# A change to a kernel

A Trainium2 kernel in raw Bass. Each change is traced through the code before it is run; then its result is given, and at the end why.

## The inputs

From the reference program:

~~~python
D_MODEL = 2048
BATCH = 1
SEQ = 256
DEPTH = 2
A_WIDTH = D_MODEL // 2
B_WIDTH = D_MODEL - A_WIDTH
A_GROUPS = 8
A_GROUP_DIM = A_WIDTH // A_GROUPS
CHUNK = 128
CONV_WIDTH = 3
ATTN_HEAD_DIM = 128
ATTN_HEADS = D_MODEL // ATTN_HEAD_DIM
DILATED_BRANCHES = ((128, 1), (512, 4), (2048, 16))
ATTN_BLOCK = 128
ROPE_THETA = 10000.0
FFN_DIM = 4 * D_MODEL
N_EVEN = (DEPTH + 1) // 2
N_ODD = DEPTH // 2
RMS_EPS = 1e-6
LN_EPS = 1e-5
ROPE_DIM = 64
Q_BLOCK = 128
NORM_EPS = 1e-6
NEG_INF = -1e30
DA_HEADS = 4
DA_QK_DIM = 64
DA_V_DIM = 128
DA_WIDTH = DA_HEADS * DA_V_DIM
DA_SUBLN_EPS = 1e-5
SW_HEADS = 16
SW_KV_HEADS = 2
SW_HEAD_DIM = 64
SW_WINDOW = 128
SW_WIDTH = SW_HEADS * SW_HEAD_DIM
SW_KV_WIDTH = SW_KV_HEADS * SW_HEAD_DIM
MLA_HEADS = 4
MLA_NOPE_DIM = 128
MLA_ROPE_DIM = 64
MLA_V_DIM = 128
MLA_Q_RANK = 512
MLA_KV_RANK = 512
MLA_WIDTH = MLA_HEADS * MLA_V_DIM
D_MIX = DA_WIDTH + SW_WIDTH + MLA_WIDTH
D_IN = 5952
_drawn_inputs = setup_inputs
def setup_inputs(seed=0):
    out = dict(first_inputs(seed))
    for name, value in second_inputs(seed + 1).items():
        if name != "x":
            out[name + "_2"] = value
    return out
def setup_inputs(seed=0):
    import zlib
    import numpy as np
    out = dict(_drawn_inputs(seed))
    spreads = {}
    factors = {'pre_norm_w_2': 3.189,
     'post_norm_w_2': 4.845,
     'diff_lambda_q1_2': 3.382,
     'diff_lambda_k1_2': 3.653,
     'diff_lambda_q2_2': 8.0,
     'diff_lambda_k2_2': 4.761,
     'diff_subln_w_2': 8.0,
     'sink_logits_2': 7.836,
     'mla_q_norm_w_2': 8.0,
     'mla_kv_norm_w_2': 8.0}
    for name, (base, spread) in spreads.items():
        noise = np.random.default_rng([zlib.crc32(name.encode()), seed]).standard_normal(out[name].shape)
        drawn = base * np.exp(spread * noise) if base else spread * noise
        out[name] = jnp.asarray(drawn.astype(out[name].dtype))
    for name, factor in factors.items():
        out[name] = (out[name] * factor).astype(out[name].dtype)
    return out
~~~

## The kernel

This version passes the check below. Parts that the changes do not touch are left out, as marked.

~~~python
import math
import numpy as np
import concourse.bass as bass
from concourse import mybir
from contextlib import ExitStack
F32 = mybir.dt.float32
F32R = mybir.dt.float32r
I32 = mybir.dt.int32
ACT = mybir.ActivationFunctionType
ALU = mybir.AluOpType
AXIS_X = mybir.AxisListType.X
P = 128
TOKENS = 256
TB = TOKENS // P
D = 2048
KB = D // P
UNITS = 16
LAYERS = 2
A_BLOCKS = 8
HEADS = 16
FFN_QUARTERS = 4
DA_HEADS, SW_BLOCKS, MLA_HEADS = 4, 8, 4
N_MIX0 = 5 * A_BLOCKS
N_OUT = KB
N_MLP = FFN_QUARTERS * 2 * KB
N_QKV = 3 * HEADS
N_DA = 4 * DA_HEADS
N_KV = 4
N_SW = 2 * SW_BLOCKS
N_LATENT = 8
N_MLA = 2 * MLA_HEADS
N_LAYER2 = N_DA + N_KV + N_SW + N_LATENT + N_MLA + N_OUT
C_MIX0 = 0
C_OUT0 = C_MIX0 + N_MIX0
C_MLP0 = C_OUT0 + N_OUT
C_QKV = C_MLP0 + N_MLP
C_OUT1 = C_QKV + N_QKV
C_MLP1 = C_OUT1 + N_OUT
C_LAYER2 = C_MLP1 + N_MLP
CHUNKS = C_LAYER2 + LAYERS * N_LAYER2
SECTIONS = (C_MLP0, C_QKV, C_MLP1, C_LAYER2, C_LAYER2 + N_LAYER2)
AHEAD = 3
LOADED = CHUNKS + AHEAD
NORM_EPS = 1e-6
LN_EPS = 1e-5
# ... lines 46 to 51 stand in the diff
COLS = 3 * P
NORMS = 6
G_PRE = 0
G_POST = G_PRE + NORMS * KB
CONV = G_POST + NORMS * KB
Q_NORM = CONV + 3 * A_BLOCKS
KV_NORM = Q_NORM + LAYERS * LATENT
SUBLN = KV_NORM + LAYERS * LATENT
SINK = SUBLN + LAYERS
INV_FREQ = SINK + LAYERS * 16
SIGN = INV_FREQ + 1
LAM_INIT = SIGN + 1
N_COLS = LAM_INIT + 2 * LAYERS
def squares_pre(n):
    return 2 * KB * n
def squares_post(n):
    return 2 * KB * n + KB
def build(nc, stream, x_t, columns, lambdas, w_spatial, b_spatial, positions, tables, out):
    ctx = ExitStack()
    with ctx:
        def sb(name, shape, dt=F32):
            return ctx.enter_context(nc.sbuf_tensor(name, shape, dt))
        sems = {}
        def sem(name):
            if name not in sems:
                sems[name] = ctx.enter_context(nc.semaphore(name))
            return sems[name]
        with nc.sbuf_tensor("raw", [P, 4, UNITS * P], F32) as raw:
# ... lines 80 to 83 left out
        with nc.sbuf_tensor("x_squares", [P, KB, TOKENS], F32) as x_squares:
            pass
        inner = sb("inner", [P, KB, 2, TOKENS], F32R)
        h = sb("h", [P, KB, TOKENS])
        with nc.sbuf_tensor("branch", [P, KB, TOKENS], F32) as branch:
            pass
        with nc.sbuf_tensor("latent", [P, 2 * LATENT, 2, TOKENS], F32R) as latent:
            pass
        sb("branch_or_latent", [P, KB, TOKENS])
        a_v = branch[:, 0:8, :].rearrange("p a b -> p (a b)").rearrange("p (n f) -> p n f", n=TB)
        spatial = branch[:, 8:12, :].rearrange("p a b -> p (a b)").rearrange("p (g t) -> p g t", g=A_BLOCKS)
        bias_s = branch[:, 12:16, :].rearrange("p a b -> p (a b)").rearrange("p (g t) -> p g t", g=A_BLOCKS)
        col = sb("col", [P, N_COLS])
        consts = sb("consts", [P, 2 * P + 3 * COLS + 2 * TOKENS])
        ident = consts[:, 0:P]
        ones = consts[:, P:2 * P]
        mask_dil = consts[:, 2 * P:2 * P + COLS]
        mask_causal = consts[:, 2 * P + COLS:2 * P + 2 * COLS]
        mask_window = consts[:, 2 * P + 2 * COLS:2 * P + 3 * COLS]
        rope1 = consts[:, 2 * P + 3 * COLS:].rearrange("p (a t) -> p a t", a=2)
        rope_q = rope1
        rope2 = sb("rope2", [P, 2, TOKENS])
        rope_s = sb("rope_s", [P, 2, TOKENS])
        y = sb("y", [P, 2, TOKENS])
        scaled = sb("scaled", [P, 2, TOKENS])
        source = sb("source", [P, 2, TOKENS])
        sq = sb("sq", [P, 2, TOKENS])
# ... lines 111 to 116 stand in the diff
        swapped = sb("swapped", [P, TOKENS])
        turned = sb("turned", [P, TOKENS])
        q_t = sb("q_t", [P, TOKENS])
        k_t = sb("k_t", [P, TOKENS])
        v_t = sb("v_t", [P, TOKENS])
        v_nat = sb("v_nat", [P, TB, P])
        kw_t = sb("kw_t", [P, TOKENS])
        vw_nat = sb("vw_nat", [P, TB, P])
        kr_t = sb("kr_t", [P, TOKENS])
        qr_t = kw_t
        gate = sb("gate", [P, TOKENS])
        tanh_g = sb("tanh_g", [P, TOKENS])
        normed = source[:, 1, :]
        prob = sb("prob", [P, 2, COLS])
        prob_t = sb("prob_t", [P, 2, COLS])
        conv_in = prob[:, 0, 0:TOKENS + 2]
        bn = prob[:, 1, 0:TB * 12].rearrange("p (n k f) -> p n k f", n=TB, k=2)
        lam_vectors = prob_t[:, :, 0:256]
        small = sb("small", [P, 74])
        minus_half = sb("minus_half", [P, TB])
        def neg_max(bank, t=None):
            return small[:, 2 * bank:2 * bank + 2] if t is None else small[:, 2 * bank + t:2 * bank + t + 1]
        def denom(bank, t=None):
            return small[:, 4 + 2 * bank:6 + 2 * bank] if t is None else small[:, 4 + 2 * bank + t:5 + 2 * bank + t]
        def inverse(bank, t=None):
            return small[:, 8 + 2 * bank:10 + 2 * bank] if t is None else small[:, 8 + 2 * bank + t:9 + 2 * bank + t]
# ... lines 143 to 151 left out
        score = [psum_bank(f"score{i}") for i in range(2)]
        head_out = psum_bank("head_out")
        extra = psum_bank("extra")
# ... lines 155 to 173 left out
        def _(sp):
# ... lines 175 to 194 left out
            for m, c in enumerate(SECTIONS):
# ... lines 196 to 213 left out
            for part in range(4):
                b = part * KB // 4
                sp.wait_ge(sem("h_ready"), KB * (NORMS - 1) + b + KB // 4)
# ... lines 217 to 219 left out
        def _(pe):
# ... lines 221 to 251 left out
            def product_last(c, s, x, m):
# ... lines 253 to 264 left out
                pe.wait_ge(sem("square_added"), squares_post(m) + KB - 1)
                column_sums(sum_sq[:, :], True, False)
# ... lines 267 to 287 left out
            def product_early(c, split0, late, order=None, hooks=None):
                order = order or list(range(KB))
                early = KB - late
                first_of[0] = order[0]
                for s in range(3):
                    pe.wait_ge(high_ready, c + s + 1)
                    pe.wait_ge(summed, c + s - 3)
                    for i, kt in enumerate(order[:early]):
# ... lines 296 to 298 left out
                            pe.wait_ge(sem("inner_ready"), split0 + i + 1)
                        high_unit(s, kt, inner)
                for s in range(3):
                    pe.wait_ge(low_ready, c + s + 1)
                    for kt in order[:early]:
                        low_unit(s, kt, inner, False)
                    for i, kt in enumerate(order[early:]):
                        if s == 0:
                            pe.wait_ge(sem("inner_ready"), split0 + early + i + 1)
                        high_unit(s, kt, inner)
                    for kt in order[early:]:
                        mm = low_unit(s, kt, inner, kt == order[-1])
                    mm.then_inc(product_done, 1)
            def column_sums(part, first, last):
                for n in range(TB):
                    mm = nc.tensor.matmul(extra[:, TOKENS + n:TOKENS + n + 1], part[:, n * P:(n + 1) * P],
                                          ones[:, 0:1], start=(first and n == 0), stop=last, skip_group_check=True)
                return mm
            def sum_over_features(part, done):
                column_sums(part, True, True).then_inc(sem(done), 1)
            def spread(r):
                pe.wait_ge(sem("root_ready"), r + 1)
                for n in range(TB):
                    mm = nc.tensor.matmul(extra[:, n * P:(n + 1) * P], root_of[:, n:n + 1].to_broadcast([P, P]), ident,
                                          start=True, stop=True, skip_group_check=True)
                mm.then_inc(sem("spread_done"), 1)
# ... lines 325 to 331 stand in the diff
                spread(r)
            def scores(u, bank, pairs, q_ready):
                q_ready()
                pe.wait_ge(sem("prob_t_ready"), at(u - 1))
                for (lo, hi, t0) in ((0, P, 0), (P, COLS, P)):
                    for i, (q, k) in enumerate(pairs):
                        mm = nc.tensor.matmul(score[bank][:, lo:hi], q[:, t0:t0 + P], k[:, 0:hi - lo],
                                              start=(i == 0), stop=(i == len(pairs) - 1))
                mm.then_inc(sem("scores_done"), 1)
            def turn_prob(u, bank, count=1):
                pe.wait_ge(sem("prob_ready"), u + count)
                for lo, to in ((0, 0), (P, P), (2 * P, 2 * P)):
                    mm = nc.tensor.transpose(score[bank][:, to:to + P], prob[:, bank, lo:lo + P], ident)
                mm.then_inc(sem("prob_turned"), count)
            def turn_value(v, o):
                pe.wait_ge(sem("v_scaled"), v + 1)
                pe.wait_ge(sem("out_read"), at(o))
                for n in range(TB):
                    mm = nc.tensor.transpose(head_out[:, TOKENS + n * P:TOKENS + (n + 1) * P],
                                             v_t[:, n * P:(n + 1) * P], ident)
                mm.then_inc(sem("v_turned"), 1)
            def weigh(u, bank, values, o, v=None, part=(0, P), count=1, last=True):
                pe.wait_ge(sem("prob_t_ready"), u + count)
                if v is not None:
                    pe.wait_ge(sem("v_ready"), v + 1)
                pe.wait_ge(sem("out_read"), at(o))
# ... lines 358 to 368 left out
            def out_section(c0, split0, late, m, order=None, hooks=None):
                product_early(c0, split0, late, order, hooks)
# ... lines 371 to 375 left out
            def mlp_section(c0, split0, n, r, m):
                def quarter(q, first, last):
# ... lines 378 to 387 left out
                    with pe.Fori(1, KB // 4 - int(last)) as i:
                        for s in range(4):
                            product(c + 4 * i + s, s, inner)
                    if last:
# ... lines 392 to 407 left out
            def stat_of_input():
                pe.wait_ge(sem("tables_landed"), 16)
                pe.wait_ge(sem("square_added"), KB)
                column_sums(sum_sq[:, :], True, False)
                column_sums(turned[:, :], False, True).then_inc(sem("stat_done"), 1)
# ... lines 413 to 486 left out
            for l in range(LAYERS):
# ... lines 488 to 496 left out
                def diff_stat(hd):
                    pe.wait_ge(sem("head_squared"), DA_HEADS * l + hd + 1)
                    pe.wait_ge(sem("scale_ready"), 5 + 7 * l + hd)
                    sum_over_features(head_sq, "stat_done")
# ... lines 501 to 561 left out
                def latent_stat(i):
                    pe.wait_ge(sem("latent_squared"), 2 * LATENT * l + i + 1)
                    pe.wait_ge(sem("scale_ready"), 9 + 7 * l + i // LATENT)
                    for n in range(TB):
                        mm = nc.tensor.matmul(extra[:, TOKENS + n:TOKENS + n + 1], latent_sq[:, i % 2, n * P:(n + 1) * P],
# ... lines 567 to 615 left out
                    if hd > 1:
                        hooks[9] = lambda: mla_weigh(hd - 2)
                    product(c + 2 * hd, (2 * hd) % 4, xs, hooks=hooks)
                    if hd == 0:
                        spread(r0 + 6)
                    latent_products(c + 2 * hd + 1, (2 * hd + 1) % 4, hd)
                    if hd:
                        mla_turns(hd - 1)
                hd = MLA_HEADS - 1
                out_section(c + N_MLA, 160 + KB * l, 2, 4 + l, hooks={
                    9: lambda: mla_weigh(hd - 1), 14: lambda: mla_scores(hd), 34: lambda: mla_turns(hd),
                    41: lambda: mla_weigh(hd)})
            stat_post(NORMS - 1, 23)
        @block.scalar
        def _(act):
            def high(c, s, units=UNITS):
                act.wait_ge(landed[s], (c - s) * 4 + 16)
                nc.scalar.activation(w_high[:, s, 0:units * P], raw[:, s, 0:units * P], ACT.Copy)\
                    .then_inc(high_ready, 1)
            def ahead(c, s, units=UNITS):
                high(c + AHEAD, (s + AHEAD) % 4, units)
            def square(src, k, s, ready):
                ready()
                act.wait_ge(sem("square_added"), at(k - 1))
                nc.scalar.activation(sq[:, s % 2, :], src, ACT.Square).then_inc(sem("squared"), 1)
# ... lines 641 to 651 stand in the diff
                nc.scalar.activation(dyn(branch, b), dyn(branch, b), ACT.Copy, scale=column(G_POST + KB * m + b))\
                    .then_inc(sem("gained"), 1)
            def out_section(c0, m, more=True):
                def one(i, s):
                    c = c0 + 4 * i + s
                    if more or not isinstance(i, int) or not s:
                        ahead(c, s)
                    square(dyn(branch, 4 * i + s), squares_post(m) + 4 * i + s, s,
                           lambda: act.wait_ge(summed, c + 1))
                    gain(m, 4 * i + s)
                def last(b, s):
                    if more:
                        ahead(c0 + b, s)
                    square(acc[s][:, 0:TOKENS], squares_post(m) + b, s,
                           lambda: act.wait_ge(product_done, c0 + b + 1))
                    nc.scalar.activation(branch[:, b, :], acc[s][:, 0:TOKENS], ACT.Copy,
                                         scale=column(G_POST + KB * m + b)).then_inc(sem("gained"), 1)
                with act.Fori(0, KB // 4 - 1) as i:
                    for s in range(4):
                        one(i, s)
                for s in range(3):
                    one(KB // 4 - 1, s)
                last(KB - 1, 3)
            def split_high(src, b, s):
                act.wait_ge(sem("source_ready"), src + 1)
                nc.scalar.activation(dyn2(inner, b, 0), source[:, s, :], ACT.Copy).then_inc(sem("inner_high"), 1)
            def mlp_section(c0, src0, m, after_first=None):
                def quarter(q, first, last):
# ... lines 680 to 690 left out
                    def one(i, s):
# ... lines 692 to 694 left out
                        if last:
                            square(dyn(branch, b), squares_post(m) + b, s,
# ... lines 697 to 700 left out
                    with act.Fori(0, KB // 4 - int(last)) as i:
                        for s in range(4):
                            one(i, s)
                    if last:
                        for s in range(3):
                            one(KB // 4 - 1, s)
                        square(branch[:, KB - 1, :], squares_post(m) + KB - 1, 3,
# ... lines 708 to 715 left out
            def swap(rot, c, s, half, to=swapped, free=None):
# ... lines 717 to 719 left out
            def exchange(src, half, to=swapped):
                for a in range(0, P, half):
                    b = a + half if (a // half) % 2 == 0 else a - half
                    cp = nc.scalar.activation(to[a:a + half, :], src[b:b + half, :], ACT.Copy)
                cp.then_inc(sem("swapped_ready"), 1)
            def exp_scores(u, bank, sink=None):
                act.wait_ge(sem("negmax_ready"), u + 1)
                for t, (lo, hi) in enumerate(((0, P), (P, COLS))):
# ... lines 728 to 732 left out
            def copy_prob(u, bank, count=1):
                act.wait_ge(sem("prob_turned"), u + count)
                nc.scalar.activation(prob_t[:, bank, :], score[bank][:, 0:COLS], ACT.Copy)\
                    .then_inc(sem("prob_t_ready"), count)
            def copy_value(v, to):
                act.wait_ge(sem("v_turned"), v + 1)
                nc.scalar.activation(to[:, :, :], head_out[:, TOKENS:].rearrange("p (n f) -> p n f", n=TB), ACT.Copy)\
                    .then_inc(sem("v_ready"), 1)
            act.wait_ge(sem("half_set"), 1)
            nc.scalar.activation(sq[:, 0, 0:TB], minus_half[:, :], ACT.Copy)
            act.wait_ge(sem("columns_landed"), 16)
            half = UNITS * P // 2
            for b in range(KB):
# ... lines 746 to 748 left out
                if b == 3:
                    act.wait_ge(sem("first_landed"), 16)
                    nc.scalar.activation(w_high[:, 0, 0:half], raw[:, 0, 0:half], ACT.Copy).then_inc(sem("first_high"), 1)
                if b == 7:
                    act.wait_ge(landed[0], 16)
                    nc.scalar.activation(w_high[:, 0, half:], raw[:, 0, half:], ACT.Copy).then_inc(high_ready, 1)
            high(1, 1)
            high(2, 2)
            for part in range(2):
                k = part * KB // 2
                nc.scalar.activation(x_squares[:, k:k + KB // 2, :], h[:, k:k + KB // 2, :], ACT.Square)\
                    .then_inc(sem("squared"), KB // 2)
            def copy_av(j):
                act.wait_ge(sem("av_turned"), j + 1)
                nc.scalar.activation(a_v[:, :, j * P:(j + 1) * P],
                                     head_out[:, 0:TOKENS].rearrange("p (n f) -> p n f", n=TB), ACT.Copy)\
                    .then_inc(sem("av_copied"), 1)
            def gelu_av(j):
                act.wait_ge(sem("av_scaled"), j + 1)
                act.wait_ge(sem("av_turned"), at(j - 1))
                nc.scalar.activation((q_t, k_t)[j % 2][:, :], scaled[:, j % 2, :], ACT.Gelu_apprx_tanh)\
# ... lines 770 to 778 left out
            def gating(j, first):
                c = A_BLOCKS + 4 * j
                for s in range(4):
                    if first and s == 0:
                        copy_av(A_BLOCKS - 1)
                    if s == 3:
                        act.wait_ge(sem("au_scaled"), j + 1)
                        act.wait_ge(sem("source_ready"), at(2 * j))
                        nc.scalar.activation(k_t[:, :], scaled[:, 1, :], ACT.Gelu_apprx_tanh)\
# ... lines 788 to 806 left out
            def head_high(hd):
                act.wait_ge(sem("head_done"), hd + 1)
                nc.scalar.activation(dyn2(inner, hd, 0), head_out[:, 0:TOKENS], ACT.Copy)\
# ... lines 810 to 839 left out
            for l in range(LAYERS):
# ... lines 841 to 843 left out
                def gate_tanh(g):
                    act.wait_ge(sem("gate_scaled"), gate0 + g + 1)
                    nc.scalar.activation(tanh_g[:, :], scaled[:, 1, :], ACT.Tanh, scale=0.5)\
                        .then_inc(sem("tanh_ready"), 1)
                def diff_square(hd):
                    act.wait_ge(sem("head_done"), done0 + hd + 1)
                    nc.scalar.activation(head_sq[:, :], head_out[:, 0:TOKENS], ACT.Square)\
# ... lines 851 to 909 left out
                for i in range(N_LATENT):
# ... lines 911 to 914 left out
                    nc.scalar.activation(latent[:, i, 0, :], scaled[:, i % 2, :], ACT.Copy,
                                         scale=latent_gain(l, i)).then_inc(sem("latent_high"), 1)
                    if i > 1:
                        act.wait_ge(sem("latent_counted"), N_LATENT * l + i - 1)
                    nc.scalar.activation(latent_sq[:, i % 2, :], scaled[:, i % 2, :], ACT.Square)\
                        .then_inc(sem("latent_squared"), 1)
                    if i == 1:
                        split_high(src0 + 11, 11, 0)
                c = c + N_LATENT
                for hd in range(MLA_HEADS):
                    s = (2 * hd) % 4
                    if hd > 1:
                        split_high(src0 + 10 + hd, 10 + hd, 0)
                    if hd:
                        exp_scores(u0 + 23 + hd, (hd - 1) % 2)
                    ahead(c + 2 * hd, s)
                    gate_tanh(12 + hd)
                    act.wait_ge(product_done, c + 2 * hd + 2)
                    act.wait_ge(sem("rot_sin"), rot0 + 18 + hd)
                    exchange(acc[(s + 3) % 4][:, TOKENS:], 32)
                    if hd:
                        copy_value(v0 + 4 + hd, v_nat)
                        copy_prob(u0 + 23 + hd, (hd - 1) % 2)
                    ahead(c + 2 * hd + 1, s + 1)
                split_high(src0 + 14, 14, 0)
                exp_scores(u0 + 27, 1)
                copy_value(v0 + 8, v_nat)
# ... lines 942 to 947 stand in the diff
                pool.wait_ge(sem("squared"), k0 + 2)
                pool.wait_ge(sem("square_added"), k0)
                if stats is not None:
                    pool.wait_ge(sem("stat_done"), stats)
                nc.gpsimd.tensor_tensor(sum_sq[:, :], sq[:, 0, :], sq[:, 1, :], ALU.add)\
                    .then_inc(sem("square_added"), 2)
                for b in range(2, count):
                    pool.wait_ge(sem("squared"), k0 + b + 1)
# ... lines 956 to 961 stand in the diff
                nc.gpsimd.tensor_tensor(root_of, mean_of, minus_half[:, :], ALU.pow).then_inc(sem("root_ready"), 1)
            nc.gpsimd.memset(minus_half[:, :], -0.5).then_inc(sem("half_set"), 1)
            nc.gpsimd.memset(conv_in[:, 0:2], 0.0).then_inc(sem("pad_set"), 1)
            pool.wait_ge(sem("half_set"), 1)
            root(0)
            pool.wait_ge(sem("spatial_landed"), 16)
            nc.gpsimd.affine_select(out=spatial, in_=spatial, compare_op=ALU.is_ge, fill=0.0, base=0,
                                    pattern=[[0, A_BLOCKS], [1, P]], channel_multiplier=-1)\
                .then_inc(sem("spatial_ready"), 1)
            pool.wait_ge(sem("av_var_ready"), 1)
            nc.gpsimd.tensor_tensor(av_root, av_var, minus_half[:, :], ALU.pow).then_inc(sem("av_root_ready"), 1)
# ... lines 973 to 988 stand in the diff
            def low(c, s, units=UNITS):
                dve.wait_ge(high_ready, c + 1)
                V.tensor_tensor(w_low[:, s, 0:units * P], raw[:, s, 0:units * P], w_high[:, s, 0:units * P],
                                ALU.subtract).then_inc(low_ready, 1)
            def ahead(c, s, units=UNITS):
                low(c + AHEAD, (s + AHEAD) % 4, units)
            def sum_halves(c, s, to=None):
                dve.wait_ge(product_done, c + 1)
                V.tensor_reduce(y[:, s % 2, :] if to is None else to, acc[s][:, :].rearrange("p (a t) -> p t a", a=2),
                                AXIS_X, ALU.add)\
                    .then_inc(summed, 1)
            def scale_by(to, c, s, scale, done):
                dve.wait_ge(summed, c + 1)
                V.tensor_tensor(to, y[:, s % 2, :], scale, ALU.mult).then_inc(sem(done), 1)
            def mean(r, count, eps, stat_sem, value):
                dve.wait_ge(sem(stat_sem), value)
                dve.wait_ge(sem("root_ready"), at(r))
                V.tensor_scalar(mean_of, extra[:, TOKENS:TOKENS + TB], 1.0 / count, eps, ALU.mult, ALU.add)\
                    .then_inc(sem("mean_ready"), 1)
            def scale_out(r, copied, to):
                dve.wait_ge(sem("spread_done"), r + 1)
                V.tensor_copy(to, extra[:, 0:TOKENS]).then_inc(sem("scale_ready"), 1)
                dve.wait_ge(sem("scale_ready"), copied + 1)
            def xs_low(n, b):
                dve.wait_ge(sem("xs_high"), KB * n + b + 1)
                V.scalar_tensor_tensor(out=xs[:, b, 1, :], in0=h[:, b, :], scalar=column(G_PRE + KB * n + b),
                                       in1=xs[:, b, 0, :], op0=ALU.mult, op1=ALU.subtract)\
                    .then_inc(sem("xs_ready"), 1)
            def norm(m, n, r, c):
# ... lines 1018 to 1032 stand in the diff
                        xs_low(n, i)
                    late = list(range(b, b + width)) if c is not None else []
                if c is not None:
                    dve.wait_ge(summed, c - 1)
                    V.tensor_copy(unused, acc[3][:, 0:TB]).then_inc(summed, 1)
                for i in late:
                    xs_low(n, i)
                if c is not None:
                    low(c + 3, 3)
            def norm_scale(r, sd, copied, c=None):
                mean(r, D, NORM_EPS, "stat_done", sd + 1)
                if c is not None:
                    for s in range(2):
                        sum_halves(c + s, s)
                scale_out(r, copied, scale_pre[:, :])
            def first_rotations(c, rot, cos, table):
                V.tensor_tensor(scaled[:, 0, :], y[:, 0, :], table[:, 0, :], ALU.mult).then_inc(sem("rot_cos"), 1)
                V.tensor_tensor(scaled[:, 1, :], y[:, 1, :], table[:, 0, :], ALU.mult).then_inc(sem("rot_cos"), 1)
                for i, (halves, to) in enumerate(((swapped, q_t), (tanh_g, k_t))):
                    dve.wait_ge(sem("swapped_ready"), rot + i + 1)
                    dve.wait_ge(sem("rotated"), rot + i)
                    V.tensor_tensor(turned[:, :], halves[:, :], table[:, 1, :], ALU.mult).then_inc(sem("rot_sin"), 1)
                    dve.wait_ge(sem("rot_sin"), rot + i + 1)
                    dve.wait_ge(sem("rot_cos"), cos + i + 1)
                    V.tensor_tensor(to[:, :], scaled[:, i, :], turned[:, :], ALU.add).then_inc(sem("rotated"), 1)
            def split_low(split, b, s):
                dve.wait_ge(sem("inner_high"), split + 1)
                V.tensor_tensor(dyn2(inner, b, 1), source[:, s, :], dyn2(inner, b, 0), ALU.subtract)\
                    .then_inc(sem("inner_ready"), 1)
            def out_section(c0, more=True):
                def one(i, s):
                    c = c0 + 4 * i + s
                    sum_halves(c, s, dyn(branch, 4 * i + s))
# ... lines 1066 to 1074 left out
            def mlp_section(c0, split0, up0):
                def quarter(q, first, last):
                    def up_four(i, first_four):
                        for s in range(4):
# ... lines 1079 to 1082 left out
                            scale_by(scaled[:, s % 2, :], c, s, scale_pre[:, :], "up_scaled")
                            dve.wait_ge(sem("up_scaled"), up + 1)
                            V.scalar_tensor_tensor(out=source[:, s % 2, :], in0=scaled[:, s % 2, :], scalar=0.0,
                                                   in1=scaled[:, s % 2, :], op0=ALU.max, op1=ALU.mult)\
# ... lines 1087 to 1094 left out
                    def one(i, s):
                        b = 4 * i + s
                        c = c0 + 2 * KB * q + KB + b
                        if first:
                            sum_halves(c, s, dyn(branch, b))
                        else:
                            sum_halves(c, s)
                            dve.wait_ge(summed, c + 1)
                            V.tensor_tensor(dyn(branch, b), dyn(branch, b), y[:, s % 2, :], ALU.add)\
                                .then_inc(sem("down_added"), 1)
                        ahead(c, s)
                    with dve.Fori(0, KB // 4 - int(last)) as i:
                        for s in range(4):
                            one(i, s)
                    if last:
# ... lines 1110 to 1114 left out
                        V.tensor_tensor(branch[:, KB - 1, :], branch[:, KB - 1, :], acc[3][:, 0:TOKENS], ALU.add)\
# ... lines 1116 to 1120 left out
            def rotate_cos(c, s, table):
                dve.wait_ge(summed, c + 1)
                V.tensor_tensor(scaled[:, 0, :], y[:, s % 2, :], table[:, 0, :], ALU.mult).then_inc(sem("rot_cos"), 1)
            def rotate(rot, cos, table, to, free):
                dve.wait_ge(sem("swapped_ready"), rot + 1)
                V.tensor_tensor(turned[:, :], swapped[:, :], table[:, 1, :], ALU.mult).then_inc(sem("rot_sin"), 1)
# ... lines 1127 to 1129 left out
                V.tensor_tensor(to[:, :], scaled[:, 0, :], turned[:, :], ALU.add).then_inc(sem("rotated"), 1)
            def mask_max(u, bank, mask, scale, neg_sink=None):
                dve.wait_ge(sem("scores_done"), u + 1)
                dve.wait_ge(sem("prob_turned"), at(u - 1))
                V.scalar_tensor_tensor(out=prob[:, bank, :], in0=score[bank][:, 0:COLS], scalar=scale, in1=mask,
                                       op0=ALU.mult, op1=ALU.add).then_inc(sem("masked"), 1)
                dve.wait_ge(sem("masked"), u + 1)
                for t, (lo, hi) in enumerate(((0, P), (P, COLS))):
# ... lines 1138 to 1143 left out
            def normalise(u, bank, sink=None):
                dve.wait_ge(sem("exp_ready"), 2 * u + 2)
                if sink is not None:
                    dve.wait_ge(sem("sink_ready"), sink + 1)
                    V.tensor_tensor(denom(bank), denom(bank), exp_sink(bank), ALU.add).then_inc(sem("sink_added"), 1)
# ... lines 1149 to 1151 left out
                for t, (lo, hi) in enumerate(((0, P), (P, COLS))):
                    op = V.tensor_scalar(prob[:, bank, lo:hi], prob[:, bank, lo:hi], inverse(bank, t), None, ALU.mult)
# ... lines 1154 to 1156 left out
            for b in range(KB):
                xs_low(0, b)
# ... lines 1159 to 1168 left out
            for part, to in enumerate((sum_sq, turned)):
                k = part * KB // 2
                dve.wait_ge(sem("squared"), k + KB // 2)
                V.tensor_reduce(to[:, :], x_squares[:, k:k + KB // 2, :].rearrange("p k t -> p t k"), AXIS_X, ALU.add)\
                    .then_inc(sem("square_added"), KB // 2)
            def scale_av(j):
                dve.wait_ge(sem("av_gelu"), at(j - 1))
                scale_by(scaled[:, j % 2, :], j, j, scale_pre[:, :], "av_scaled")
# ... lines 1177 to 1187 left out
            def gating(j, first):
# ... lines 1189 to 1192 left out
                if first:
# ... lines 1194 to 1201 left out
                    V.tensor_scalar(av_var, av_moments[:, 1:4:2], LN_EPS, None, ALU.add).then_inc(sem("av_var_ready"), 1)
# ... lines 1203 to 1206 left out
                scale_by(scaled[:, 1, :], c + 1, 1, scale_pre[:, :], "bx_scaled")
                dve.wait_ge(sem("bx_scaled"), j + 1)
                dve.wait_ge(sem("gc_ready"), j + 1)
                V.tensor_tensor(conv_in[:, 2:], scaled[:, 1, :], v_t[:, :], ALU.mult).then_inc(sem("conv_in_ready"), 1)
                dve.wait_ge(sem("conv_in_ready"), j + 1)
                V.tensor_scalar(q_t[:, :], conv_in[:, 0:TOKENS], column(CONV + j), None, ALU.mult)\
                    .then_inc(sem("tap"), 1)
                for tap in (1, 2):
                    dve.wait_ge(sem("tap"), 3 * j + tap)
                    V.scalar_tensor_tensor(out=q_t[:, :], in0=conv_in[:, tap:tap + TOKENS],
                                           scalar=column(CONV + A_BLOCKS * tap + j), in1=q_t[:, :],
                                           op0=ALU.mult, op1=ALU.add).then_inc(sem("tap"), 1)
                ahead(c + 1, 1)
                dve.wait_ge(sem("mix_done"), at(j))
                for n in range(TB):
                    src = a_v[:, n, :].rearrange("p (j f) -> p j f", f=P)
                    op = V.tensor_scalar(v_nat[:, n, :], dyn(src, j), av_moments[:, 2 * n:2 * n + 1],
                                         av_root[:, n:n + 1], ALU.subtract, ALU.mult)
                op.then_inc(sem("av_staged"), 1)
                sum_halves(c + 2, 2)
                scale_by(scaled[:, 0, :], c + 2, 2, scale_pre[:, :], "gb_scaled")
                dve.wait_ge(sem("gb_scaled"), j + 1)
                dve.wait_ge(sem("tap"), 3 * j + 3)
                V.tensor_tensor(source[:, 0, :], scaled[:, 0, :], q_t[:, :], ALU.mult).then_inc(sem("source_ready"), 1)
# ... lines 1231 to 1233 left out
                scale_by(scaled[:, 1, :], c + 3, 3, scale_pre[:, :], "au_scaled")
                dve.wait_ge(sem("mix_done"), j + 1)
                for n in range(TB):
                    op = V.tensor_tensor(turned[:, n * P:(n + 1) * P], head_out[:, n * P:(n + 1) * P], dyn(bias_s, j),
                                         ALU.add)
# ... lines 1239 to 1241 left out
                V.tensor_tensor(source[:, 1, :], k_t[:, :], turned[:, :], ALU.mult).then_inc(sem("source_ready"), 1)
# ... lines 1243 to 1260 left out
            link(V.tensor_scalar(kw_t[:, :], kw_t[:, :], column(INV_FREQ), None, ALU.mult))
            for i, (turn, shift) in enumerate(((0.25, math.pi / 2), (0.0, 0.0))):
                link(V.tensor_scalar(kr_t[:, :], kw_t[:, :], 1.0 / two_pi, turn, ALU.mult, ALU.add))
                link(V.tensor_scalar(kr_t[:, :], kr_t[:, :], round_to_int, None, ALU.add))
                link(V.tensor_scalar(kr_t[:, :], kr_t[:, :], round_to_int, None, ALU.subtract))
                link(V.scalar_tensor_tensor(out=rope2[:, i, :], in0=kr_t[:, :], scalar=-pi_high, in1=kw_t[:, :],
                                            op0=ALU.mult, op1=ALU.add))
                for part in (-pi_mid, -pi_low):
                    link(V.scalar_tensor_tensor(out=rope2[:, i, :], in0=kr_t[:, :], scalar=part, in1=rope2[:, i, :],
                                                op0=ALU.mult, op1=ALU.add))
                link(V.tensor_scalar(rope2[:, i, :], rope2[:, i, :], shift, limit, ALU.add, ALU.min))
# ... lines 1272 to 1275 left out
            for i in range(2):
                link(V.tensor_tensor(products[:, :, i], pairs[:, :, i, 0], pairs[:, :, i, 1], ALU.mult))
            V.tensor_reduce(lam_dot, tanh_g[:, :].rearrange("p (i f) -> p i f", f=64), AXIS_X, ALU.add)\
                .then_inc(sem("dots_ready"), 1)
            V.tensor_scalar(neg_sinks, col[:, SINK:SINK + 16 * LAYERS], -1.0, None, ALU.mult).then_inc(sem("sinks_ready"), 1)
            V.tensor_tensor(subln_gain, col[:, SUBLN:SUBLN + LAYERS], col[:, LAM_INIT + LAYERS:LAM_INIT + 2 * LAYERS],
                            ALU.mult).then_inc(sem("gains_ready"), 1)
# ... lines 1283 to 1288 left out
            def scaled_tables(table, to, scale, done, count):
                for i in range(2):
                    op = V.tensor_tensor(to[:, i, :], table[:, i, :], scale, ALU.mult)
# ... lines 1292 to 1320 left out
            def head_low_out(hd):
                dve.wait_ge(sem("inner_high"), 80 + hd + 1)
                V.tensor_copy(source[:, 0, :], head_out[:, 0:TOKENS]).then_inc(sem("out_read"), 1)
                dve.wait_ge(sem("out_read"), hd + 1)
                V.tensor_tensor(dyn2(inner, hd, 1), source[:, 0, :], dyn2(inner, hd, 0), ALU.subtract)\
# ... lines 1326 to 1332 left out
            link(V.tensor_tensor(lam, lam, col[:, LAM_INIT:LAM_INIT + LAYERS], ALU.add))
            dve.wait_ge(sem("sine_ready"), 2)
            link(V.tensor_scalar(rope2[:, 1, :], rope2[:, 1, :], column(SIGN), None, ALU.mult))
# ... lines 1336 to 1341 left out
            for l in range(LAYERS):
# ... lines 1343 to 1348 left out
                def gate_in(c, s, g):
                    if not isinstance(g, int) or g:
                        dve.wait_ge(sem("tanh_ready"), gate0 + g)
                    scale_by(scaled[:, 1, :], c, s, scale_pre[:, :], "gate_scaled")
                def gate_out(g, to=gate[:, :], used=0):
                    dve.wait_ge(sem("tanh_ready"), gate0 + g + 1)
                    dve.wait_ge(sem("source_ready"), 144 + gate0 + g - used)
                    V.scalar_tensor_tensor(out=to, in0=tanh_g[:, :], scalar=1.0, in1=scaled[:, 1, :],
                                           op0=ALU.add, op1=ALU.mult).then_inc(sem("gate_ready"), 1)
                def diff_finish(hd):
                    scale_out(r0 + 1 + hd, 5 + 7 * l + hd, scale_lat[:, 0, :])
                    V.scalar_tensor_tensor(out=normed[:, :], in0=head_out[:, 0:TOKENS], scalar=dyn_col(subln_gain, l),
                                           in1=scale_lat[:, 0, :], op0=ALU.mult, op1=ALU.mult)\
# ... lines 1362 to 1364 left out
                    V.scalar_tensor_tensor(out=source[:, 0, :], in0=normed[:, :], scalar=0.5, in1=gate[:, :],
                                           op0=ALU.mult, op1=ALU.mult).then_inc(sem("source_ready"), 1)
                def finish(o, g, done, gate_of=gate[:, :]):
# ... lines 1368 to 1371 left out
                    V.scalar_tensor_tensor(out=source[:, 0, :], in0=normed[:, :], scalar=0.5, in1=gate_of,
                                           op0=ALU.mult, op1=ALU.mult).then_inc(sem("source_ready"), 1)
                def combine(hd):
# ... lines 1375 to 1378 left out
                    V.tensor_scalar(inverse(1), inverse(1), dyn_col(lam, l), None, ALU.mult).then_inc(sem("lam_inverse"), 1)
                    dve.wait_ge(sem("lam_inverse"), DA_HEADS * l + hd + 1)
                    for t, (lo, hi) in enumerate(((0, P), (P, COLS))):
                        op = V.tensor_scalar(prob[:, 1, lo:hi], prob[:, 1, lo:hi], inverse(1, t), None, ALU.mult)
                    op.then_inc(sem("second_scaled"), 1)
                    dve.wait_ge(sem("second_scaled"), DA_HEADS * l + hd + 1)
                    for t, (lo, hi) in enumerate(((0, P), (P, COLS))):
                        op = V.scalar_tensor_tensor(out=prob[:, 0, lo:hi], in0=prob[:, 0, lo:hi], scalar=inverse(0, t),
                                                    in1=prob[:, 1, lo:hi], op0=ALU.mult, op1=ALU.subtract)
                    op.then_inc(sem("prob_ready"), 2)
                def diff_mean(hd):
                    mean(r0 + 1 + hd, P, SUBLN_EPS, "stat_done", sd0 + hd + 2)
# ... lines 1391 to 1475 left out
                for i in range(N_LATENT):
# ... lines 1477 to 1481 left out
                    scale_by(scaled[:, i % 2, :], c + i, i, scale_pre[:, :], "latent_scaled")
# ... lines 1483 to 1487 left out
                    V.scalar_tensor_tensor(out=latent[:, i, 1, :], in0=scaled[:, i % 2, :], scalar=latent_gain(l, i),
                                           in1=latent[:, i, 0, :], op0=ALU.mult, op1=ALU.subtract)\
# ... lines 1490 to 1497 left out
                mla_gates = [gate[:, :], step[:, 0, :]]
# ... lines 1499 to 1502 left out
                for hd in range(MLA_HEADS):
# ... lines 1504 to 1523 left out
                    V.tensor_tensor(q_t[:, :], acc[s + 1][:, 0:TOKENS], scale_lat[:, 0, :], ALU.mult)
                    V.tensor_tensor(k_t[:, :], acc[s + 1][:, TOKENS:], scale_lat[:, 1, :], ALU.mult)\
                        .then_inc(sem("nope_ready"), 1)
                    V.tensor_tensor(turned[:, :], swapped[:, :], rope_q[:, 1, :], ALU.mult).then_inc(sem("rot_sin"), 1)
                    dve.wait_ge(sem("v_turned"), v0 + 5 + hd)
                    V.tensor_tensor(v_t[:, :], acc[s3][:, 0:TOKENS], scale_lat[:, 1, :], ALU.mult)\
                        .then_inc(sem("v_scaled"), 1)
                    V.tensor_tensor(scaled[:, 0, :], acc[s3][:, TOKENS:], rope_q[:, 0, :], ALU.mult).then_inc(summed, 1)
                    dve.wait_ge(summed, c_u + 1)
                    dve.wait_ge(sem("rot_sin"), rot0 + 19 + hd)
                    V.tensor_tensor(qr_t[:, :], scaled[:, 0, :], turned[:, :], ALU.add).then_inc(sem("rotated"), 1)
# ... lines 1535 to 1542 left out
            norm(NORMS - 1, None, 23, None)
def weight_stream(w_in_ab, w_out_ab, w_qkv, w_o, w_up, w_down, w_in_2, w_uq_2, w_ukv_2, w_out_2):
# ... lines 1545 to 1549 left out
    def blocks(w, first, count=1, width=P):
        for i in range(count):
            put(w[:, first + width * i:first + width * (i + 1)])
    w = w_in_ab[0]
    width = A_BLOCKS * P
    blocks(w, width, A_BLOCKS)
    for j in range(A_BLOCKS):
        for part in (3, 4, 2, 0):
            blocks(w, part * width + P * j)
# ... lines 1559 to 1599 left out
def per_feature(sink_logits_2, gains_pre, gains_post, conv_w, q_norm, kv_norm, subln):
    col = np.zeros((P, N_COLS), np.float32)
    for i, g in enumerate(gains_pre):
        col[:, G_PRE + KB * i:G_PRE + KB * (i + 1)] = g.reshape(KB, P).T
    for i, g in enumerate(gains_post):
# ... lines 1605 to 1660 left out
~~~

## The check

Each version is built for the chip and then run in the instruction-level simulator with its race detector on. The run must end, and the outputs must be finite and agree with the reference within bounds. A version can fail by a data race, a semaphore race, a deadlock, NaN or inf, wrong values, a read of memory that it has not written, or a refusal by the build. The simulator fills memory that was never written with NaN and refuses most reads of bytes that still belong to an earlier tile.

## Change 1, to the kernel above

~~~diff
--- before.py
+++ after.py
@@ -46,6 +46,7 @@
 SUBLN_EPS = 1e-5
 MASKED = -1e30
 NORM_GROUPS = [(0, 1), (1, 1)] + [(b, 2) for b in range(2, KB, 2)]
+POOL_STEPS = (6, 10, 14)
 STAT_AT, SPREAD_AT = 0, 6
 LATE = 4
 LATENT = 4
@@ -111,6 +112,7 @@
         sum_sq = sb("sum_sq", [P, TOKENS])
         step = sb("step", [P, 2, TOKENS])
         latent_sq = step
+        square_pairs, pair_sums, pool_steps = (sq, source), y, (step, scaled)
         head_sq = step[:, 0, :]
         scale_pre = sb("scale_pre", [P, TOKENS])
         scale_lat = sb("scale_lat", [P, 2, TOKENS])
@@ -325,7 +327,8 @@
             def stat_pre(n, copied):
                 pe.wait_ge(sem("scale_ready"), at(copied))
                 pe.wait_ge(sem("square_added"), squares_pre(n) + KB)
-                sum_over_features(sum_sq[:, :], "stat_done")
+                column_sums(pair_sums[:, 0, :], True, False)
+                column_sums(pair_sums[:, 1, :], False, True).then_inc(sem("stat_done"), 1)
             def stat_post(m, r):
                 pe.wait_ge(sem("squared"), squares_post(m) + KB)
                 column_sums(sq[:, 1, :], False, True).then_inc(sem("square_added"), 1)
@@ -641,11 +644,18 @@
             def input_high(n, b):
                 nc.scalar.activation(xs[:, b, 0, :], h[:, b, :], ACT.Copy,
                                      scale=column(G_PRE + KB * n + b)).then_inc(sem("xs_high"), 1)
+            def copy_scale(r):
+                act.wait_ge(sem("spread_done"), r + 1)
+                nc.scalar.activation(swapped[:, :], extra[:, 0:TOKENS], ACT.Copy).then_inc(sem("scale_copied"), 1)
             def norm_input(n, c):
+                copy_scale(2 * n - 1 if n < 4 else 8 * n - 25)
                 for b in range(KB):
                     act.wait_ge(sem("h_ready"), KB * (n - 1) + b + 1)
                     input_high(n, b)
-                    square(h[:, b, :], squares_pre(n) + b, b, lambda: None)
+                    if b % 2:
+                        act.wait_ge(sem("square_added"), squares_pre(n) + max(b - 3, 0))
+                        nc.scalar.activation(square_pairs[b // 2 % 2][:, :, :], h[:, b - 1:b + 1, :], ACT.Square)\
+                            .then_inc(sem("squared"), 2)
                 high(c + 3, 3)
             def gain(m, b):
                 act.wait_ge(sem("squared"), squares_post(m) + b + 1)
@@ -942,6 +952,7 @@
                 copy_prob(u0 + 27, 1)
                 split_high(src0 + 15, 15, 0)
                 out_section(c + N_MLA, 4 + l, l < LAYERS - 1)
+            copy_scale(23)
         @block.gpsimd
         def _(pool):
             def add_squares(k0, stats=None, count=KB):
@@ -956,6 +967,30 @@
                     pool.wait_ge(sem("square_added"), k0 + b)
                     nc.gpsimd.tensor_tensor(sum_sq[:, :], sum_sq[:, :], sq[:, b % 2, :], ALU.add)\
                         .then_inc(sem("square_added"), 1)
+            def pool_step(m, i):
+                b = POOL_STEPS[i]
+                if i == 0:
+                    pool.wait_ge(sem("scale_copied"), m + 1)
+                if i > 1:
+                    pool.wait_ge(sem("h_ready"), KB * m + POOL_STEPS[i - 2] + 2)
+                pool.wait_ge(sem("gained"), KB * m + b + 2)
+                nc.gpsimd.tensor_tensor(pool_steps[i % 2][:, :, :], branch[:, b:b + 2, :],
+                                        swapped[:, :].unsqueeze(1).to_broadcast([P, 2, TOKENS]), ALU.mult)\
+                    .then_inc(sem("pool_stepped"), 1)
+            def add_pairs(k0, first, last):
+                for j in range(first, last):
+                    pool.wait_ge(sem("squared"), k0 + 2 * j + 2)
+                    pool.wait_ge(sem("square_added"), k0 + 2 * j if j > 1 else k0)
+                    nc.gpsimd.tensor_tensor(pair_sums[:, :, :], square_pairs[0][:, :, :] if j == 1 else pair_sums[:, :, :],
+                                            square_pairs[j % 2][:, :, :], ALU.add)\
+                        .then_inc(sem("square_added"), 4 if j == 1 else 2)
+            def steps_and_squares(m, n):
+                pool_step(m, 0)
+                add_pairs(squares_pre(n), 1, 2)
+                pool_step(m, 1)
+                add_pairs(squares_pre(n), 2, 4)
+                pool_step(m, 2)
+                add_pairs(squares_pre(n), 4, 8)
             def root(r):
                 pool.wait_ge(sem("mean_ready"), r + 1)
                 pool.wait_ge(sem("spread_done"), at(r))
@@ -973,16 +1008,18 @@
             for m in range(3):
                 add_squares(squares_post(m), m + 1, KB - 1)
                 root(2 * m + 1)
-                add_squares(squares_pre(m + 1))
+                steps_and_squares(m, m + 1)
                 root(2 * m + 2)
             for l in range(LAYERS):
                 add_squares(squares_post(3 + l), 4 + 5 * l, KB - 1)
                 root(7 + 8 * l)
-                add_squares(squares_pre(4 + l))
+                steps_and_squares(3 + l, 4 + l)
                 for i in range(7):
                     root(8 + 8 * l + i)
             add_squares(squares_post(NORMS - 1), 14, KB - 1)
             root(23)
+            for i in range(len(POOL_STEPS)):
+                pool_step(NORMS - 1, i)
         @block.vector
         def _(dve):
             V = nc.vector
@@ -1018,15 +1055,24 @@
                 mean(r, D, NORM_EPS, "square_added", squares_post(m) + KB)
                 dve.wait_ge(sem("spread_done"), r + 1)
                 late = []
+                stepped_blocks = (KB - 2 * len(POOL_STEPS)) * m
                 for i, (b, width) in enumerate(NORM_GROUPS):
                     scale = extra[:, 0:TOKENS].unsqueeze(1).to_broadcast([P, width, TOKENS])
                     stepped = score[i % 2][:, 0:width * TOKENS].rearrange("p (a t) -> p a t", a=width)
-                    dve.wait_ge(sem("gained"), KB * m + b + width)
-                    V.tensor_tensor(stepped, branch[:, b:b + width, :], scale, ALU.mult)\
-                        .then_inc(sem("step_ready"), width)
-                    if late:
-                        xs_low(n, late.pop(0))
-                    dve.wait_ge(sem("step_ready"), KB * m + b + width)
+                    if b in POOL_STEPS:
+                        k = POOL_STEPS.index(b)
+                        stepped = pool_steps[k % 2][:, :, :]
+                        if late:
+                            xs_low(n, late.pop(0))
+                        dve.wait_ge(sem("pool_stepped"), len(POOL_STEPS) * m + k + 1)
+                    else:
+                        dve.wait_ge(sem("gained"), KB * m + b + width)
+                        V.tensor_tensor(stepped, branch[:, b:b + width, :], scale, ALU.mult)\
+                            .then_inc(sem("step_ready"), width)
+                        stepped_blocks += width
+                        if late:
+                            xs_low(n, late.pop(0))
+                        dve.wait_ge(sem("step_ready"), stepped_blocks)
                     V.tensor_tensor(h[:, b:b + width, :], h[:, b:b + width, :], stepped, ALU.add)\
                         .then_inc(sem("h_ready"), width)
                     for i in late:
~~~

### Trace

1. Hunks in order.
- Constant `POOL_STEPS = (6, 10, 14)`.
- Aliases: `square_pairs` = (`sq`, `source`), `pair_sums` = `y`, `pool_steps` = (`step`, `scaled`). No allocation is added.
- PE `stat_pre`: two `column_sums` over `y` replace one over `sum_sq`. Bank `extra`, semaphore `stat_done`.
- ACT: `copy_scale` copies `extra` to `swapped` and raises `scale_copied`. `norm_input` squares two blocks at a time into `sq` or `source`, with `squared` +2.
- ACT tail: `copy_scale(23)`.
- Pool: `pool_step`, `add_pairs`, `steps_and_squares`. They touch `branch`, `swapped`, `sq`, `source`, `step`, `scaled` and `y`, and raise `pool_stepped` and `square_added`.
- Pool main order: the new calls replace `add_squares(squares_pre(...))`, and three steps are added at the tail.
- DVE `norm`: blocks 6, 10 and 14 take the Pool product; `step_ready` is recounted.

2. Indices of `copy_scale`. `2 * n - 1 if n < 4 else 8 * n - 25` gives 1, 3, 5 for n=1..3, then 7 and 15 for n=4, 5. The tail gives 23. Pool's post roots are `2 * m + 1` = 1, 3, 5, then `7 + 8 * l` = 7, 15, then 23. These agree. `scale_copied` therefore counts 1..6, and Pool waits `m + 1` for m=0..5.

3. Counts of the pair squares. Take n=1, so k0 = `squares_pre(1)` = 32. The post sums of m=0 end at `squares_post(0) + KB` = 32, the last one raised by PE after its read of `sq[:, 1, :]`.
- ACT b=1 waits 32 and writes `sq`; b=3 waits 32 and writes `source`; `squared` reaches 36.
- Pool j=1 waits `squared` 36 and `square_added` 32, adds both pairs into `y`, and raises by 4 to 36.
- ACT b=5 waits 34 (met by 36) and overwrites `sq`; b=7 waits 36 and overwrites `source`. Both were read by j=1.
- Pool j=2 waits 38 and 36, and raises to 38. ACT b=9 waits 38 and overwrites the `sq` that j=2 read.
- ACT b=15 waits 44, raised by j=5, the last reader of `source`. Pool j=7 waits 48 and 46 and raises to 48 = k0 + 16.
PE waits `squares_pre(n) + KB` = 48, so the totals match and no buffer is overwritten early.

4. Does `stat_pre` still compute the same sum? `y[:, 0, :]` holds even blocks and `y[:, 1, :]` odd ones. The first call has start only at n=0; by the Trainium skill's page on PSUM that clears the bits of the whole bank, so column n=1 is overwritten and the second call accumulates on both columns. `stat_done` still rises once. The sum is whole.

5. Can Pool, ACT and DVE block each other? For m=0, n=1:
- Pool step 0 needs `scale_copied` 1 and `gained` 8. Both come from ACT before or at the start of `norm_input`.
- j=1 needs h blocks 0 to 3, which DVE makes without Pool. Step 1 follows.
- DVE at block 6 calls `xs_low(4)`, needing ACT's `input_high(4)`, which follows b=3's wait of 32. It then waits `pool_stepped` 1.
- At block 8, `xs_low(6)` needs ACT past b=5, hence j=1. At block 10, `xs_low(8)` needs ACT past b=7, hence j=1 again.
- At block 12, `xs_low(10)` needs ACT past b=9, hence j=2, whose h blocks 4 and 5 are done.
- At block 14, `xs_low(12)` needs ACT past b=11, waiting 40 from j=3; j=3 needs h blocks 6 and 7, done. Step 2 then needs `h_ready` 8, also done.
- j=4..7 follow with h blocks 8 to 15. No cycle.

6. DVE counts. Non-Pool widths are 1+1+2+2+2+2 = 10, and `stepped_blocks` starts at `(16 - 6) * m` = 10m. For m=5 it runs from 50 to 60. `pool_stepped` waits are 3m+1 to 3m+3. `h_ready` still rises 16 per norm, so SP's wait of 80+b+4 holds. The visible lines show no other waiter on `step_ready`.

7. Is `step` or `scaled` overwritten too soon? Step 2 reuses `step` and waits `h_ready` at `KB * m + POOL_STEPS[0] + 2` = 16m+8, raised by the DVE add that read step 0. Step 0 of the next norm comes after a Pool `root`, which waits `mean_ready` from a later DVE instruction. `latent_sq`, `head_sq` and `mla_gates[1]` also live in `step`: their uses precede the post mean, and the next writers on ACT come after `norm_input` has waited on all sixteen `h_ready`. For `scaled`, the last rotation and gate uses precede the post `mean`, and the add for block 10 precedes later DVE writes.

8. Is `y` or `source` disturbed between the Pool sums and the PE read? `norm_scale` calls `mean(..., "stat_done", sd + 1)` before `sum_halves`, so the next DVE write of `y` follows the PE read. New `source` writes follow the same mean in the printed sections. `sum_sq` stays with the post sums. What the left-out caller does between `norm` and `norm_scale` cannot be checked.

9. `swapped`: who reads it while ACT writes? Earlier `turned` products on DVE precede the post mean, which leads through `mean_ready`, `root_ready` and `spread_done` to the copy. Pool's last read (step 2) leads through `pool_stepped` and `h_ready` 16n to ACT's b=15 wait, before ACT can reuse `swapped`. Closed by `act.wait_ge(sem("h_ready"), KB * (n - 1) + b + 1)`.

10. `branch` on Pool is guarded by `gained` 16m+b+2; the next writer there, `latent` included, follows the DVE add that waits for `pool_stepped`. All Pool operands are fp32 in SBUF; none is PSUM, which the skill's page forbids to this engine. That is why the copy to `swapped` exists.

11. Is `extra` accessed safely? ACT's copy and DVE's `V.tensor_tensor(stepped, ..., scale, ...)` both wait only on `spread_done` r+1 (DVE adds `gained`, raised earlier by ACT). Two engines may read one bank at once, and nothing orders them. The Trainium skill's PSUM page counts read against read as a collision on silicon. As a memory race it is none, since neither writes; whether the check's detector flags reads of one bank is not shown. The next PE write into `extra` waits `square_added` k0+16, which follows the ACT squares and the last DVE add, so writes are ordered after both readers.

12. The final norm: Pool steps with m=5 follow `root(23)`; ACT copies after the last `out_section`; `late` is empty since c is None. Nothing waits on a missing increment.

13. Weighing: counts, buffer reuse and order close on the printed lines. The riskiest new access is the Pool write of `step` and `scaled`, closed by `pool.wait_ge(sem("h_ready"), KB * m + POOL_STEPS[i - 2] + 2)` and the mean-to-root chain. The remaining doubt is the concurrent ACT and DVE read of bank `extra`, a possible bank conflict rather than a certain one. The forecast is a pass, with that conflict as the likeliest failure.

Verdict before the run: it passes the check (chance of passing: 66 in 100).

### Result

The version failed with a data race.

~~~text
PsumBankConflict: PSUM bank conflict (core 0): DVE READ(extra) and the earlier Activation READ(extra) both use PSUM bank 7, partitions 0-31, and nothing orders them: the earlier instruction is Activation instruction #152 and engine DVE is only synchronized with Activation instructions through #150.
Prior Instruction I-11817 : ACT Activation wait:S[spread_done]>=2 out=[dt.float32@swapped_set:[[256, 128], [1, 256]]] in=[dt.float32@extra_set:[[512, 128], [1, 256]], 0, 1, 0] func=ActivationFunctionType.Copy  update:S[scale_copied]++1
Current Instruction I-15735 : DVE TensorTensor wait:S[gained]>=1 out=[dt.float32@score0_set:[[512, 128], [1, 256]]] in=[dt.float32@branch_set:[[4096, 128], [1, 256]], dt.float32@extra_set:[[512, 128], [1, 256]]] op=AluOpType.mult  update:S[step_ready]++1
~~~

## Trying a fix

Step 11 found this: Activation's `copy_scale` read of `extra` (instruction #152, raising `scale_copied`) and the `V.tensor_tensor` of DVE (waiting `gained` 1) both follow `spread_done` 2 and share bank 7, partitions 0-31, unordered. DVE must wait for `scale_copied` `m + 1`, covering all six norms.

~~~diff
--- before.py
+++ after.py
@@ -1057,4 +1057,5 @@
                 late = []
                 stepped_blocks = (KB - 2 * len(POOL_STEPS)) * m
+                dve.wait_ge(sem("scale_copied"), m + 1)
                 for i, (b, width) in enumerate(NORM_GROUPS):
                     scale = extra[:, 0:TOKENS].unsqueeze(1).to_broadcast([P, width, TOKENS])
~~~

The copy now ends before DVE first multiplies from `extra`, and later DVE products inherit that order. The copy needs only `spread_done` and comes before ACT's first `h_ready` wait, so no printed cycle forms; the tail copy gives count 6 for the final norm. The left-out ACT lines between `out_section` and `norm_input` could still block, or another race could have been hidden. Those risks are small beside the closed conflict. Chance of passing: 85 in 100.

The patched version failed with a data race.

~~~text
RaceCondition: Single-core race (core 0)
WRITE(score1) without proper synchronization with prior op READ(score1) which is DVE instruction #2896, but this WRITE is only synchronized with DVE instructions through #2895.
Prior Instruction I-20184 : DVE TensorTensor out=[dt.float32@h_set+1024:[[4096, 128], [1, 512]]] in=[dt.float32@h_set+1024:[[4096, 128], [1, 512]], dt.float32@score1_set:[[512, 128], [1, 512]]] op=AluOpType.add  update:S[h_ready]+=2
[cut]
~~~

### A second try, on top of the first

The bank conflict is gone, and a race that it hid shows. DVE writes `score1` while its add I-20184, instruction #2896, may still read it; `h_set+1024` is block 4, group `i` = 3. `score[i % 2]` gives `score1` again to group 5, block 8. Before the change, group 4's product followed that add, and the wait for its `step_ready` proved the add finished. Change 1 made group 4 a Pool group, so DVE waits `pool_stepped`, and the last DVE instruction proved finished is #2895. The write in the message is cut, so group 5 is recounted. Block 12 repeats the slip. A repair must leave a waited DVE product between uses: alternate banks over DVE groups alone, giving 0, 1, 0, 1, 0, 1. An `h_ready` wait would also serve, but this needs no new wait.

~~~diff
--- before.py
+++ after.py
@@ -1060,5 +1060,6 @@
                 for i, (b, width) in enumerate(NORM_GROUPS):
                     scale = extra[:, 0:TOKENS].unsqueeze(1).to_broadcast([P, width, TOKENS])
-                    stepped = score[i % 2][:, 0:width * TOKENS].rearrange("p (a t) -> p a t", a=width)
+                    bank = (i - sum(p < b for p in POOL_STEPS)) % 2
+                    stepped = score[bank][:, 0:width * TOKENS].rearrange("p (a t) -> p a t", a=width)
                     if b in POOL_STEPS:
                         k = POOL_STEPS.index(b)
~~~

Block 8 now writes `score0`, whose last reader, the add of block 2, precedes the product of block 4 that DVE waited for. Block 12 writes `score1`, and the wait on block 8's product covers the add of block 4. No count or space changes. The add of block 10 from `scaled` is likewise followed by a waited product. A further race in left-out lines around `step`, `source` or `y` remains possible, but the printed chains close. Chance of passing: 80 in 100.

The patched version passed the check.

The pass confirms both edits together. The first edit alone failed, the second alone was not run, and the patched version was not run on a chip. The patch cures both faults. DVE gives up starting its products from `extra` before ACT's copy ends. The second cause says that a repair "must leave a waited DVE product between uses"; not so: as it goes on to say, an `h_ready` wait would also serve. It also leaves out in which norm the order was lost. Where `c` is given, `xs_low(n, 4)` comes before the product of block 8 and waits for `xs_high`, which ACT raises only after `h_ready` has shown the add of block 4 finished; `xs_low(n, 8)` does the same for block 12. In the final norm `c` is None, `late` is empty and no such wait exists, so by the printed lines the race on `score1` is there alone.

## Why change 1 failed

The deciding rule comes from the check's message and from the Trainium skill's PSUM page: two different engines on one bank and quadrant conflict, reads against reads included. Before the change ACT had no `copy_scale`; in the printed norm lines DVE alone read the spread scale.

The second fault has its own rule: queue order on DVE does not show that a read has finished, so a write that reuses the bytes needs an explicit drain of DVE or a wait, direct or through another engine, on that read or on a later DVE compute instruction. The waited product of the group in between gave that for each `score` bank, until Pool took over every second group from block 6 on. In the final norm nothing else gave it; in the others the `xs_high` wait of `xs_low` still did.

A chip would be harmed when the reads of `extra` overlap: the page reports `PSUM_COLLISION`, status 1004 and mostly wrong data for a ScalarE read against a VectorE read. This kernel on a chip: not run.

The trace in hindsight. Step 11 went wrong. It found the exact pair, rightly said that nothing orders the two reads and cited the page that counts read against read as a collision, then treated it as unknown whether the check flags it. Step 13 called the conflict possible rather than certain. The printed waits settle that nothing orders the pair: both reads follow `spread_done` r+1, and DVE's extra wait, `gained`, is met for block 0 by an ACT instruction issued before the copy.

A second fault was missed. Step 6 recounted `step_ready` as a count, but no step asked what else its wait protected: the reuse of the `score` banks. Step 12 noted that `late` is empty in the final norm but did not see that the `xs_high` waits, the only other order between the adds and the reuse of `score1`, go with it. Step 13's claim that buffer reuse closes on the printed lines therefore fails.

The counts in steps 2, 3, 5 and 6 hold, including 48 for `square_added` and 60 for `step_ready` at m=5.

To carry over. When a change makes a second engine read a PSUM bank that another engine is already reading, look for a wait between the two reads themselves; a shared wait on the producer does not order them, and on trn2 a read against a read in one bank and quadrant collides. When a change moves instructions to another engine, also ask which buffer reuse their waits had been protecting.
